# A change to a kernel

A Trainium2 kernel in raw Bass. Each change is traced through the code before it is run; then its result is given, and at the end why.

## The inputs

From the reference program:

~~~python
D_MODEL = 1024
BATCH = 1
SEQ = 1024
DEPTH = 2
DEC_BATCH = 8
DEC_SEQ = 1
PAST_LEN = 4096
PAGE_SIZE = 128
N_META = 16
N_A_LAYERS = DEPTH // 2
N_B_LAYERS = DEPTH - N_A_LAYERS
HG_HEADS = 8
HG_KDIM = 128
HG_VDIM = D_MODEL // HG_HEADS
HG_FDIM = HG_HEADS * HG_KDIM
HG_CHUNK = 64
LB_FLOOR = 1e-30
MLA_HEADS = 8
KV_LORA = 256
Q_LORA = 384
NOPE_DIM = 128
ROPE_DIM = 64
V_DIM = 128
ROPE_THETA = 10000.0
ATTN_SCALE = (NOPE_DIM + ROPE_DIM) ** -0.5
Q_BLOCK = 128
MASK_VALUE = -1e30
D_FF = 4 * D_MODEL
EPS = 1e-6
kernel_name = "yoco_hgrn2_mla_decoder_step"
~~~

The reference program's inputs, by name, type and shape:

~~~text
x_prompt: float32 [1, 1024, 1024]
x_sample: float32 [8, 1, 1024]
state_hgrn: float32 [1, 8, 8, 128, 128]
cache_ckv: float32 [320, 128, 256]
cache_krope: float32 [320, 128, 64]
page_table: int32 [8, 32]
meta_tokens: float32 [16, 1024]
norm_mix: float32 [2, 1024]
norm_mlp: float32 [2, 1024]
norm_final: float32 [1024]
hg_wq: float32 [1, 1024, 1024]
hg_wf: float32 [1, 1024, 1024]
hg_wi: float32 [1, 1024, 1024]
hg_wg: float32 [1, 1024, 1024]
hg_gnorm: float32 [1, 1024]
hg_wo: float32 [1, 1024, 1024]
hg_lower_bounds: float32 [1, 1024]
norm_kv: float32 [1024]
w_dkv: float32 [1024, 256]
kv_norm: float32 [256]
w_kr: float32 [1024, 64]
w_uk: float32 [256, 8, 128]
w_uv: float32 [256, 8, 128]
w_dq: float32 [1, 1024, 384]
q_norm: float32 [1, 384]
w_uq: float32 [1, 384, 8, 192]
w_o: float32 [1, 1024, 1024]
w_up: float32 [2, 1024, 4096]
w_down: float32 [2, 4096, 1024]
~~~

## The kernel

This version passes the check below. Parts that the changes do not touch are left out, as marked.

~~~python
from contextlib import ExitStack
import numpy as np
import concourse.bass as bass
from concourse import mybir
F32 = mybir.dt.float32
F32R = mybir.dt.float32r
I32 = mybir.dt.int32
ALU = mybir.AluOpType
ACT = mybir.ActivationFunctionType
AX = mybir.AxisListType
P = 128
D = 1024
# ... lines 13 to 20 left out
FULL = PROMPT // P
# ... lines 22 to 119 left out
def split_blocks(k, pool, count, widths=(WB, WB), first=0):
    nc, n0, per = k.nc, k.n_w + first, len(widths)
    assert n0 % 2 == 0 and per % 2 == 0 and count % per == 0
    with pool.Fori(0, count // per) as i:
        for j, width in enumerate(widths):
# ... lines 125 to 127 left out
            raw, high, low = (w[:, slot, 0:width] for w in (k.w_raw, k.w_hi, k.w_lo))
            nc.gpsimd.tensor_copy(high, raw).then_inc(k.w_hi_done, 1)
            pool.wait_ge(k.w_hi_done, n + 1)
            nc.gpsimd.tensor_tensor(low, raw, high, ALU.subtract).then_inc(k.w_split, 1)
def split_block(k, pool, n, width):
    nc, slot = k.nc, n % 2
    raw, high, low = (w[:, slot, 0:width] for w in (k.w_raw, k.w_hi, k.w_lo))
    pool.wait_ge(k.w_loaded[slot], (n // 2 + 1) * 16)
    pool.wait_ge(k.w_used, n + 1)
    nc.gpsimd.tensor_copy(high, raw).then_inc(k.w_hi_done, 1)
    pool.wait_ge(k.w_hi_done, n + 1)
    nc.gpsimd.tensor_tensor(low, raw, high, ALU.subtract).then_inc(k.w_split, 1)
def split_scaled(k, pool, n, width, gain, count):
    nc, slot = k.nc, n % 2
    raw, high, low = (w[:, slot, 0:KD * width] for w in (k.w_raw, k.w_hi, k.w_lo))
# ... lines 143 to 147 left out
    nc.gpsimd.tensor_copy(high, raw).then_inc(k.w_hi_done, 1)
    pool.wait_ge(k.w_hi_done, n + 1)
    nc.gpsimd.tensor_tensor(low, raw, high, ALU.subtract).then_inc(k.w_split, 1)
# ... lines 151 to 220 left out
def load_tokens(k):
# ... lines 222 to 224 left out
    with ExitStack() as mem:
# ... lines 226 to 229 left out
        first, last, consts, ident_in, filled = (k.sem(n) for n in (
            "x_first", "x_last", "consts", "ident_in", "filled"))
# ... lines 232 to 237 left out
        with nc.Block() as block:
# ... lines 239 to 248 left out
            def _(act):
                act.dma_start(k.ident[:, :], dr["ident"]).then_inc(ident_in, 16)
                for dst, src in small:
                    act.dma_start(dst[:, :] if dst.shape != src.shape else dst, src,
                                  allow_slow_non_contiguous=True).then_inc(consts, 16)
# ... lines 254 to 256 left out
                act.wait_ge(consts, 16 * len(small))
# ... lines 258 to 307 left out
UNIT_NAMES = ("v0 v1 i0 i1 v2 i2 i3 i4 i5 half whole0 whole1 k0 k1 k2 kv0 kv1 kv2 one0 one1 "
              "late o0 o1 o2 sums back0 back1 back2").split()
# ... lines 310 to 325 left out
def hgrn(k, w_out):
# ... lines 327 to 335 left out
    with ExitStack() as mem:
# ... lines 337 to 347 left out
        S = sb("S", [P, NT + 1, P])
# ... lines 349 to 361 left out
        consts = sem("consts")
# ... lines 363 to 382 left out
        with nc.Block() as block:
# ... lines 384 to 416 left out
            def _(pe):
# ... lines 418 to 443 left out
                def inner_scores(h, u, lhs, rhs, tail):
# ... lines 445 to 447 left out
                    if tail:
                        makers.append(lambda m: part(m, 0, FULL * SIDE, lhs, FULL * P, rhs, FULL * P, TAIL))
# ... lines 450 to 573 left out
            def _(act):
                for j in range(SIDES):
                    at = slice(j * SIDE, (j + 1) * SIDE)
                    act.dma_start(level_mask[at, :, :], dr["level_mask"][at, 0:INNER, at]).then_inc(consts, 16)
                for dst, src in ((lb[:, :, 0], dr["hg_lower_bounds"][0]), (g_head[:, :], dr["hg_gnorm"][0])):
                    act.dma_start(dst, src.rearrange("(t p) -> p t", p=P),
                                  allow_slow_non_contiguous=True).then_inc(consts, 16)
# ... lines 581 to 693 left out
                def high(head):
                    src = o_head[:, :] if head >= HEADS - 2 else o_back[:, head, :]
                    if head >= HEADS - 2:
                        act.wait_ge(o_ready, head + 1)
                    else:
                        act.wait_ge(back[head], 16)
                    nc.scalar.activation(k.xg_hi[:, head, :], src, ACT.Copy).then_inc(k.hi_ready, 1)
                h = HEADS - 1
                for slot in range(SLOTS):
                    rec(h, slot)
                    if slot == 0:
                        act.wait_ge(k.g_done, g_out0)
                        for head in EARLY_HEADS:
                            high(head)
                    elif slot == 1:
                        evac(h, 3)
                high(h)
                act.wait_ge(s_stored, 32 * HEADS + 32)
            @block.vector
            def _(dve):
# ... lines 714 to 726 left out
                dve.wait_ge(consts, (SIDES + 2) * 16)
# ... lines 728 to 1023 left out
        a_there, a_hi_there, a_ready = (k.sem(f"{n}{layer}") for n in ("a_there", "a_hi_there", "a_ready"))
# ... lines 1025 to 1178 left out
def latents(k, keys):
# ... lines 1180 to 1186 left out
    with ExitStack() as mem:
# ... lines 1188 to 1201 left out
        csq, csq_added, c_root, c_done, c_hi, kr_lin, roped, kr_hi, consts, tok_there = (
            k.sem("c_" + n) for n in ("sq", "added", "root", "done", "hi", "kr_lin", "roped", "kr_hi",
                                      "consts", "tok"))
        c_lin, cleared = k.sem("c_lin"), k.sem("c_cleared")
        with nc.Block() as block:
# ... lines 1207 to 1229 left out
            def _(act):
                act.wait_ge(cleared, 1)
                for at in (0, ROPE):
                    act.dma_start(keys.cos[at:at + ROPE, :], dr["cos"]).then_inc(consts, 16)
                    act.dma_start(keys.sin[at:at + ROPE, :], dr["sin"]).then_inc(consts, 16)
                    act.dma_start(keys.rot[at:at + ROPE, at:at + ROPE], dr["rot"]).then_inc(consts, 16)
                act.dma_start(g_c[:, :], dr["kv_norm"].rearrange("(t p) -> p t", p=P),
                              allow_slow_non_contiguous=True).then_inc(consts, 16)
# ... lines 1238 to 1261 left out
            def _(pe):
# ... lines 1263 to 1284 left out
                pe.wait_ge(consts, 112)
                turn_product(k, pe, (g0 + G_TURN, (g0 + G_TURN) % 2), rot, kr32, kr_lin, 1)
                product(4, G_Q1)
                g, outs, w = g0 + G_Q2, banks(k, (g0 + G_Q2) % 2), w_parts(k, 1, P)
                pe.wait_ge(k.w_split, w0 + 5 + 3)
                pe.wait_ge(k.g_free, g - 1)
                for t in range(KD):
                    last = products(nc, outs, w, x, (t,), KD)
                    if t == KD - 1:
                        last.then_inc(k.g_done, 1)
                    if t == 0:
                        free_block(k, pe, g)
                        pe.wait_ge(c_done, KC)
                        pe.wait_ge(roped, 1)
                    for i in range(2 * t, min(2 * t + 2, NT)):
                        turn_token_tile(i)
            @block.vector
            def _(dve):
                link = Chain(dve, k.dve_chain, k.n_dve)
                def take_query(t):
                    g = g0 + Q_AT[t]
                    dve.wait_ge(k.g_done, g + 1)
                    nc.vector.tensor_tensor(in3(q32[:, t, :]), tile(k, g % 2), in3(k.rstd[:, :]),
                                            ALU.mult).then_inc(k.g_free, 1)
                link(nc.vector.memset(keys.pick[:, :, :], 0.0))
                for c in range(NB):
                    link(nc.vector.memset(keys.pick[c * SIDE:(c + 1) * SIDE, c, :], 1.0 / SIDE))
                norm_dve_root(k, dve, sq[:, 0, :], k.rstd[:, :], nn0)
                for t in range(KC):
                    g = g0 + G_C + t
                    dve.wait_ge(k.g_done, g + 1)
                    nc.vector.tensor_tensor(in3(c32[:, t, :]), tile(k, g % 2), in3(k.rstd[:, :]),
                                            ALU.mult).then_inc(k.g_free, 1)
                    dve.wait_ge(k.g_free, g + 1)
                    dve.sem_inc(c_lin, 1)
                dve.wait_ge(csq, KC)
                link(nc.vector.tensor_tensor(sq[:, 0, :], sq[:, 0, :], sq[:, 1, :], ALU.add))
                dve.sem_inc(csq_added, 1)
                g = g0 + G_R
                dve.wait_ge(k.g_done, g + 1)
                nc.vector.tensor_tensor(in3(kr32[:, :]), tile(k, g % 2, ROPE), in3(k.rstd[0:ROPE, :]),
                                        ALU.mult).then_inc(k.g_free, 1)
                dve.wait_ge(k.g_free, g + 1)
                dve.sem_inc(kr_lin, 1)
                dve.wait_ge(c_root, 1)
                nc.vector.reciprocal(total[:, :], total[:, :]).then_inc(k.g_free, 1)
                dve.wait_ge(k.g_free, g0 + G_CN + 1)
                dve.wait_ge(consts, 112)
                for t in range(KC):
                    nc.vector.scalar_tensor_tensor(out=c32[:, t, :], in0=c32[:, t, :], scalar=g_c[:, t:t + 1],
                                                   in1=total[:, :], op0=ALU.mult,
                                                   op1=ALU.mult).then_inc(c_done, 1)
                take_query(0)
                dve.wait_ge(c_done, KC)
                link(nc.vector.tensor_copy(k.ckv_one[:, :, :], c32[:, :, SEQ:NTOK]))
                g = g0 + G_TURN
                dve.wait_ge(k.g_done, g + 1)
                rope_parts(k, link, dve, kr32[:, :], tile(k, g % 2, ROPE), cos, sin, sq[0:ROPE, 1, :],
                           kr32[:, :])
                nc.vector.tensor_copy(k.kr_one[:, :], kr32[:, SEQ:NTOK]).then_inc(k.g_free, 1)
                dve.sem_inc(roped, 1)
                for t in range(KC):
                    dve.wait_ge(c_hi, t + 1)
                    link(nc.vector.tensor_tensor(keys.c_lo[:, t, :], c32[:, t, :], keys.c_hi[:, t, :],
                                                 ALU.subtract))
                dve.wait_ge(kr_hi, 2)
                link(nc.vector.tensor_tensor(keys.kr_lo[0:ROPE, :], kr32[:, :], keys.kr_hi[0:ROPE, :],
                                             ALU.subtract))
                link(nc.vector.tensor_copy(keys.kr_lo[ROPE:P, :], keys.kr_lo[0:ROPE, :]))
                take_query(1)
                take_query(2)
                dve.wait_ge(k.g_free, g0 + N_G)
                k.n_dve = link.base + link.n
    k.n_w += 6
    k.n_scaled += 6
    k.n_g += N_G
    k.n_m += NT
    k.m_read = [m_read[b] + (NT + 1 - b) // 2 for b in range(2)]
    k.n_norm += 1
    k.n_stored += 96
# ... lines 1365 to 1370 stand in the diff
def between(s):
    h, step = s // FULL, s % FULL
    p = h // 2 + 1
    if h + 1 == HEADS:
        return (), ()
    q, kn = (lambda c: ("q", h + 1, c)), (lambda c: ("k", h + 1, c))
    v, rope, turn = (lambda c: ("v", p, c)), (lambda c: ("rope", p, c)), (lambda c: ("turn", p, c))
    if h % 2 == 0:
        table = (((q(0),), (q(1),)), ((q(2),), (kn(0),)), ((), (kn(1),)), ((v(0),), (v(1),)),
                 ((), ()), ((), ()), ((), (v(2),)), ((), (v(3),)))
        return table[step] if 2 * p < HEADS else tuple(tuple(x for x in side if x[0] != "v") for side in table[step])
    return ((((rope(0),), (rope(1),)), ((rope(2),), (q(0),)), ((turn(0),), (q(1),)), ((turn(1),), (turn(2),)),
             ((q(2),), (kn(0),)), ((kn(1),), ()), ((), ()), ((), ()))[step])
# ... lines 1384 to 1408 stand in the diff
        for a in range(-(-(unit(s)[1] + 1) // 4)):
            turn_at[s, a] = n_turns
            n_turns += 1
        if s % 4 == 0 and s:
            turn_at["o", s // 4 - 1] = n_turns
            n_turns += 1
    turn_at["o", UNITS // 4 - 1] = n_turns
    def turns(s):
        return [(turn_at[s, a // 4], range(a, min(a + 4, unit(s)[1] + 1))) for a in range(0, unit(s)[1] + 1, 4)]
    block_of = {("k", 0): 0, ("v", 0): 1, ("rope", 0): 2, ("q", 0): 3}
    for h in range(1, HEADS):
        block_of["q", h] = 4 + 6 * ((h - 1) // 2) + (0 if h % 2 else 4)
        block_of["k", h] = block_of["q", h] + 1
        if h % 2 and h + 1 < HEADS:
            block_of["v", (h + 1) // 2] = block_of["q", h] + 2
            block_of["rope", (h + 1) // 2] = block_of["q", h] + 3
    n_blocks = len(block_of)
    last_piece = {("q", NB - 1), ("k", 1), ("v", 3), ("rope", NB - 1)}
    cq = {"hi": k.xg_hi, "lo": k.xg_lo}
    ckv = {"hi": keys.c_hi, "lo": keys.c_lo}
    w_of = {"hi": k.w_hi, "lo": k.w_lo}
    qn = [{"hi": k.xg_hi[:, 3 + b, :], "lo": k.xg_lo[:, 3 + b, :]} for b in range(2)]
    kn = [{"hi": k.xg_hi[:, 5 + b, :], "lo": k.xg_lo[:, 5 + b, :]} for b in range(2)]
    qr = [k.xg_hi[:, 7, :], k.xg_lo[:, 7, :]]
    kr = (keys.kr_lo[:, :], keys.kr_hi[:, :])
    flat = k.G[:, :, :, :].rearrange("p a b n -> p (a b) n")
    with ExitStack() as mem:
        def sb(name, shape, dt=F32):
            return mem.enter_context(nc.sbuf_tensor(name, shape, dt))
        assert nc.sbuf_base == keys.end
        v = sb("a_v", [P, 2, FULL, 2 * P])
        prob = sb("prob", [P, 2, SEQ])
        pt = sb("a_pt", [P, FULL, P])
        o_rows = sb("a_o_rows", [P, 4, P])
        o_head = sb("a_o_head", [P, 2, 4 * P])
        cq_sq = nc.alloc_sbuf_tensor_at("a_cq_sq", [P, 2, T], F32, offset=keys.end + CQ_SQ_AT)
        qr32 = sb("a_qr32", [P, T])
        q32 = sb("a_q32", [P, 2, TC])
        turned = sb("a_turned", [P, TC])
        causal = sb("causal", [P, P])
        root_rows = turned[0:NB * SIDE, :]
        top, bottom, total, share = (sb("a_" + n, [P, 4]) for n in ("top", "bottom", "total", "share"))
        def sem(n):
            return k.sem("a_" + n)
        consts, rope_half = sem("consts"), sem("rope_half")
        piece_done, piece_out = sem("piece_done"), sem("piece_out")
        hi_there, low_there, roped = sem("hi_there"), sem("low_there"), sem("roped")
        scored, max_there, exp_there = sem("scored"), sem("max"), sem("exp")
        turn_done, turn_out = sem("turn_done"), sem("turn_out")
        valued, o_there = sem("valued"), sem("o_there")
        summed, rooted, inverted, back, back_out = (sem(n) for n in ("summed", "rooted", "inverted", "back", "back_out"))
        def cq_of(t):
            return keys.q32[:, t, :]
        def cq_gain(t):
            return k.g_q[:, t:t + 1]
        def cq_square(t):
            return cq_sq[:, t % 2, :]
        o_stored = [sem("o_stored0"), sem("o_stored1")]
        def cols(c, n=TC):
            return slice(c * n, (c + 1) * n)
        def slot(s):
            return k.G[:, :, :, :].rearrange("p a b n -> p (a b n)")[:, (s % 2) * 1024:(s % 2 + 1) * 1024]
        def bank(x):
            n = number[x]
            return flat[:, FIRST_BANKS[n] if n < len(FIRST_BANKS) else FILL_BANK, :]
        def before_in_bank(x):
            n = number[x]
            at = list(FIRST_BANKS) + [FILL_BANK] * (len(pieces) - len(FIRST_BANKS))
            return max([j + 1 for j in range(n) if at[j] == at[n]], default=0)
        with nc.Block() as block:
            @block.sync
            def _(sp):
                def load_q(b, h):
                    load_block(k, sp, w0 + b, b % 2, KQ, NOPE,
                               w_uq[:, h, 0:NOPE].rearrange("(t p) n -> p t n", p=P))
                def load_k(b, h):
                    load_block(k, sp, w0 + b, b % 2, KC, P, w_uk[:, h, :].rearrange("(t p) n -> p t n", p=P))
                def load_v(b, p):
                    load_block(k, sp, w0 + b, b % 2, KC, 2 * P,
                               w_uv[:, 2 * p:2 * p + 2, :].rearrange("(t p) o n -> p t (o n)", p=P))
                def load_rope(b, p):
                    sp.wait_ge(k.w_split, w0 + b + 1)
                    dst = k.w_raw[:, b % 2, 0:KQ * P].rearrange("p (t o n) -> p t o n", t=KQ, n=ROPE)
                    for a, there in enumerate((rope_half, k.w_loaded[b % 2])):
                        sp.dma_start(dst[:, :, a, :], w_uq[:, 2 * p + a, NOPE:NOPE + ROPE].rearrange(
                            "(t p) n -> p t n", p=P)).then_inc(there, 16)
                        if a == 0:
                            sp.wait_ge(rope_half, (p + 1) * 16)
                load_rope(2, 0)
                load_q(3, 0)
                for h in range(1, HEADS):
                    if h % 2 == 0:
                        load_rope(block_of["rope", h // 2], h // 2)
                    load_q(block_of["q", h], h)
                    load_k(block_of["k", h], h)
                    if h % 2 and h + 1 < HEADS:
                        load_v(block_of["v", (h + 1) // 2], (h + 1) // 2)
                sp.wait_ge(k.w_split, w0 + n_blocks + 2)
                w_kv = k.w_raw[:, :, :].rearrange("p a n -> p (a n)").rearrange("p (t h n) -> p t h n", t=KC, n=P)
                sp.dma_start(w_kv, w_uk.rearrange("(t p) h n -> p t h n", p=P)).then_inc(k.uk_in, 16)
            @block.gpsimd
            def _(pool):
                for b, width in ((1, KC * 2 * P), (2, KQ * P), (3, KQ * P)):
                    split_block(k, pool, w0 + b, width)
                split_blocks(k, pool, 18, (KQ * P, KC * P, KC * 2 * P, KQ * P, KQ * P, KC * P), first=4)
                split_blocks(k, pool, 2, (KQ * P, KC * P), first=22)
            @block.tensor
            def _(pe):
                def q_piece(x, w_slot):
                    _, h, c = x
                    return products(nc, [bank(x)[:, 0:TC]], w_parts(k, w_slot, P),
                                    lambda part, t, _: cq[part][:, t, cols(c)], range(KQ), KQ)
                def k_piece(x, w_slot):
                    _, h, c = x
                    return products(nc, [bank(x)], w_parts(k, w_slot, P),
                                    lambda part, t, _: ckv[part][:, t, cols(c, KEY_COLS_1)], range(KC), KC)
                def v_piece(x, w_slot):
                    _, p, c = x
                    for a in range(2):
                        j = 2 * c + a
                        last = products(nc, [bank(x)[:, a * 2 * P:(a + 1) * 2 * P]],
                                        lambda part, t: ckv[part][:, t, j * P:(j + 1) * P],
                                        lambda part, t, _: w_of[part][:, w_slot, t * 2 * P:(t + 1) * 2 * P],
                                        range(KC), KC)
                    return last
                def turn_piece(x):
                    _, p, c = x
                    pe.wait_ge(piece_out, number["rope", p, c] + 1)
                    return nc.tensor.matmul(bank(x)[:, 0:TC], keys.rot[:, :], qr32[:, cols(c)], start=True, stop=True)
                def piece(x):
                    pe.wait_ge(piece_out, before_in_bank(x))
                    kind = x[0]
                    if kind == "turn":
                        last = turn_piece(x)
                    else:
                        b = block_of[kind, x[1]]
                        if x[2] == 0:
                            pe.wait_ge(k.w_split, w0 + b + 3)
                        last = {"q": q_piece, "rope": q_piece, "k": k_piece, "v": v_piece}[kind](x, b % 2)
                    last.then_inc(piece_done, 1)
                def scores(s):
                    h, i = unit(s)
                    b, q, n_keys = h % 2, cols(i, P), (i + 1) * P
                    if s >= 2:
                        pe.wait_ge(exp_there, s - 1)
                    if i == ORDER_ROWS[0]:
                        pe.wait_ge(piece_out, number["k", h, 1] + 1)
                    for a in range(0, n_keys, 512):
                        at = slice(a, min(a + 512, n_keys))
                        for x, y in ORDER:
                            nc.tensor.matmul(slot(s)[:, at], qn[b][x][:, q], kn[b][y][:, at],
                                             start=((x, y) == ORDER[0]), stop=False)
                        for y in range(2):
                            ins = nc.tensor.matmul(slot(s)[:, at], qr[b][:, q], kr[y][:, at], start=False, stop=(y == 1))
                    ins.then_inc(scored, 1)
                def turn_probs(s):
                    pe.wait_ge(exp_there, s + 1)
                    for g, tiles in turns(s):
                        if g >= 2:
                            pe.wait_ge(turn_out, g - 1)
                        for x, j in enumerate(tiles):
                            ins = pe.transpose(k.M[:, g % 2, cols(x, P)], prob[:, s % 2, cols(j, P)], k.ident[:, :])
                        ins.then_inc(turn_done, 1)
                def turn_out_rows(r):
                    g = turn_at["o", r]
                    pe.wait_ge(o_there, 4 * r + 4)
                    pe.wait_ge(turn_out, g - 1)
                    for x in range(4):
                        ins = pe.transpose(k.M[:, g % 2, cols(x, P)], o_rows[:, x, :], k.ident[:, :])
                    ins.then_inc(turn_done, 1)
                def values(s):
                    h, i = unit(s)
                    pe.wait_ge(turn_out, turns(s)[-1][0] + 1)
                    pe.wait_ge(o_there, s)
                    if s % (2 * FULL) == 0:
                        pe.wait_ge(piece_out, number["v", h // 2, 3] + 1)
                    for j in range(i + 1):
# ... lines 1586 to 1592 stand in the diff
                    piece(x)
                pe.wait_ge(k.sq_added, sq0 + KQ)
                for c in range(NB):
                    last = nc.tensor.matmul(k.M[c * SIDE:(c + 1) * SIDE, 0, 0:TC], k.ones[:, 0:SIDE],
                                            qr32[:, cols(c)], start=True, stop=True)
                last.then_inc(summed, 1)
                pe.wait_ge(k.x_ready, x0 + KQ)
                for x in FIRST_ROPE:
                    piece(x)
                pe.wait_ge(inverted, 1)
                for c in range(NB):
                    if c == 2:
# ... lines 1605 to 1611 stand in the diff
                scores(1)
                for s in range(UNITS):
                    after_scores, after_values = between(s)
                    turn_probs(s)
                    if s + 2 < UNITS:
                        scores(s + 2)
                    if s % 4 == 0 and s:
                        turn_out_rows(s // 4 - 1)
                    for x in after_scores:
                        piece(x)
                    values(s)
                    for x in after_values:
                        piece(x)
                turn_out_rows(UNITS // 4 - 1)
            @block.scalar
            def _(act):
                act.dma_start(causal[:, :], dr["causal"]).then_inc(consts, 16)
                def high(x):
                    kind, h, c = x
                    if h >= 2:
                        act.wait_ge(scored, FULL * (h - 1))
                    if kind == "q":
                        act.wait_ge(piece_out, number[x] + 1)
                        nc.scalar.activation(qn[h % 2]["hi"][:, cols(c)], q32[:, c % 2, :], ACT.Copy).then_inc(hi_there, 1)
                    elif kind == "k":
                        act.wait_ge(piece_done, number[x] + 1)
                        nc.scalar.activation(kn[h % 2]["hi"][:, cols(c, KEY_COLS_1)], bank(x), ACT.Copy).then_inc(hi_there, 1)
                def split_high(h):
                    at = slice((h % 2) * ROPE, (h % 2 + 1) * ROPE)
                    act.wait_ge(roped, h // 2 + 1)
                    if h >= 2:
                        act.wait_ge(scored, FULL * (h - 1))
                    nc.scalar.activation(qr[h % 2][at, :], qr32[at, :], ACT.Copy).then_inc(hi_there, 1)
                def exps(s):
                    n_keys = (unit(s)[1] + 1) * P
                    act.wait_ge(max_there, s + 1)
                    if s >= 2:
                        act.wait_ge(turn_done, turns(s - 2)[-1][0] + 1)
                    nc.scalar.activation(prob[:, s % 2, 0:n_keys], slot(s)[:, 0:n_keys], ACT.Exp,
                                         bias=bottom[:, s % 4:s % 4 + 1], scale=ATTN_SCALE,
                                         accum_out=total[:, s % 4:s % 4 + 1]).then_inc(exp_there, 1)
                def copy_turned(s):
                    if s:
                        act.wait_ge(valued, s)
                    for g, tiles in turns(s):
                        n = len(tiles)
                        act.wait_ge(turn_done, g + 1)
                        nc.scalar.activation(pt[:, tiles[0]:tiles[0] + n, :],
                                             k.M[:, g % 2, 0:n * P].rearrange("p (j n) -> p j n", n=P),
                                             ACT.Copy).then_inc(turn_out, 1)
                def copy_rows(r):
                    g = turn_at["o", r]
                    act.wait_ge(turn_done, g + 1)
                    if r >= 2:
                        act.wait_ge(o_stored[r % 2], r // 2 * 16)
                    nc.scalar.activation(o_head[:, r % 2, :], k.M[:, g % 2, :], ACT.Copy).then_inc(turn_out, 1)
                def store_rows(r):
                    act.wait_ge(turn_out, turn_at["o", r] + 1)
                    act.dma_start(scratch[r // 2, :, cols(r % 2, 4 * P)], o_head[:, r % 2, :]).then_inc(o_stored[r % 2], 16)
                for t in range(KQ):
                    norm_act_tile(k, act, t, cq_of, cq_gain, cq_square, k.xg_hi, sq0)
                for x in FIRST_K:
                    high(x)
                act.wait_ge(summed, 1)
                nc.scalar.activation(root_rows, k.M[0:NB * SIDE, 0, 0:TC], ACT.Sqrt, bias=k.eps[0:NB * SIDE, 0:1],
                                     scale=1.0 / QL).then_inc(rooted, 1)
# ... lines 1678 to 1686 stand in the diff
                    after_scores, after_values = between(s)
                    copy_turned(s)
                    if s % 4 == 0 and s:
                        copy_rows(s // 4 - 1)
                    for x in after_scores:
                        if x[0] in "qk":
                            high(x)
                    if s + 2 < UNITS:
                        exps(s + 2)
                    if s % 4 == 0 and s:
                        store_rows(s // 4 - 1)
                    for x in after_values:
                        if x[0] in "qk":
# ... lines 1700 to 1707 stand in the diff
                    act.wait_ge(o_stored[b], HEADS * 16)
            @block.vector
            def _(dve):
                link = Chain(dve, k.dve_chain, k.n_dve)
                def freed(x):
                    if (x[0], x[2]) in last_piece:
                        dve.sem_inc(k.w_used, 1)
                def q_out(x):
                    _, h, c = x
                    at = q32[:, c % 2, :]
                    dve.wait_ge(piece_done, number[x] + 1)
                    nc.vector.tensor_tensor(at, bank(x)[:, 0:TC], k.rstd[:, cols(c)], ALU.mult).then_inc(piece_out, 1)
                    freed(x)
                    dve.wait_ge(piece_out, number[x] + 1)
                    if c == NB - 1:
                        nc.vector.tensor_copy(k.q_one[:, h, :], at[:, SEQ - c * TC:NTOK - c * TC])
                    dve.wait_ge(hi_there, high_at[x])
                    nc.vector.tensor_tensor(qn[h % 2]["lo"][:, cols(c)], at, qn[h % 2]["hi"][:, cols(c)], ALU.subtract)
                def k_out(x):
                    _, h, c = x
                    at = cols(c, KEY_COLS_1)
                    dve.wait_ge(hi_there, high_at[x])
                    nc.vector.tensor_tensor(kn[h % 2]["lo"][:, at], bank(x), kn[h % 2]["hi"][:, at],
                                            ALU.subtract).then_inc(piece_out, 1)
                    freed(x)
                def v_out(x):
                    _, p, c = x
                    dve.wait_ge(piece_done, number[x] + 1)
                    if p >= 2:
                        dve.wait_ge(valued, 2 * FULL * (p - 1))
                    nc.vector.tensor_copy(v[:, p % 2, 2 * c:2 * c + 2, :].rearrange("p a n -> p (a n)"),
                                          bank(x)).then_inc(piece_out, 1)
                    freed(x)
                def rope_out(x):
                    _, p, c = x
                    dve.wait_ge(piece_done, number[x] + 1)
                    nc.vector.tensor_tensor(qr32[:, cols(c)], bank(x)[:, 0:TC], k.rstd[:, cols(c)],
                                            ALU.mult).then_inc(piece_out, 1)
                    freed(x)
                def turn_out_piece(x):
                    _, p, c = x
                    at = cols(c)
                    dve.wait_ge(piece_done, number[x] + 1)
                    nc.vector.tensor_tensor(turned[:, :], bank(x)[:, 0:TC], keys.sin[:, at], ALU.mult).then_inc(piece_out, 1)
                    link(nc.vector.tensor_tensor(qr32[:, at], qr32[:, at], keys.cos[:, at], ALU.mult))
                    link(nc.vector.tensor_tensor(qr32[:, at], qr32[:, at], turned[:, :], ALU.add))
                    if c == NB - 1:
                        dve.sem_inc(roped, 1)
                        for a in range(2):
                            nc.vector.tensor_copy(k.qr_one[:, 2 * p + a, :], qr32[a * ROPE:(a + 1) * ROPE, SEQ:NTOK])
                def split_low(h):
                    at, other = (slice(a * ROPE, (a + 1) * ROPE) for a in (h % 2, 1 - h % 2))
                    dve.wait_ge(hi_there, high_at["split", h, 0])
                    nc.vector.tensor_tensor(qr[h % 2][other, :], qr32[at, :], qr[h % 2][at, :],
                                            ALU.subtract).then_inc(low_there, 1)
                def out(x):
                    {"q": q_out, "k": k_out, "v": v_out, "rope": rope_out, "turn": turn_out_piece}[x[0]](x)
                def maxima(s):
                    i = unit(s)[1]
                    b = slice(s % 4, s % 4 + 1)
                    own = slot(s)[:, cols(i, P)]
                    dve.wait_ge(scored, s + 1)
                    link(nc.vector.tensor_tensor(own, own, causal[:, :], ALU.add))
                    link(nc.vector.reduce_max(top[:, b], slot(s)[:, 0:(i + 1) * P], AX.X))
                    nc.vector.tensor_scalar(bottom[:, b], top[:, b], -ATTN_SCALE, None, ALU.mult).then_inc(max_there, 1)
                def rows_out(s):
                    b = slice(s % 4, s % 4 + 1)
                    dve.wait_ge(exp_there, s + 1)
                    link(nc.vector.reciprocal(share[:, b], total[:, b]))
                    dve.wait_ge(valued, s + 1)
                    if s % 4 == 0 and s:
# ... lines 1779 to 1785 stand in the diff
                    out(x)
# ... lines 1787 to 1795 stand in the diff
                    after_scores, after_values = between(s)
                    if s + 2 < UNITS:
                        maxima(s + 2)
                    for x in after_scores:
                        out(x)
                    rows_out(s)
                    for x in after_values:
# ... lines 1803 to 1810 stand in the diff
    k.n_x += KQ
SPAN = 4
CHUNKS = 2
TILES = PAGES // CHUNKS
GROUPS_1 = TILES // SPAN
RING = 4
TURNED = 6
LANE = 32
KEY_COLS = SPAN * KV
PAIR_COLS = SPAN * P
EARLY = SEQ // (SPAN * P)
def spans_of(n):
    return [n] if n < EARLY else [EARLY + (n - EARLY) * GROUPS_1 + j for j in range(GROUPS_1)]
def chunk_of(u):
    return u if u < EARLY else EARLY + (u - EARLY) // GROUPS_1
def sample_attention(k, scratch):
    nc, dr = k.nc, k.dram
    every = DEC * CHUNKS
    steps = EARLY + every
    with ExitStack() as mem:
        def sb(name, shape, dt=F32):
            return mem.enter_context(nc.sbuf_tensor(name, shape, dt))
        pages = sb("pages", [P, RING, TILES * KV])
        ropes = sb("ropes", [P, RING, TILES * ROPE])
        turned = sb("keys_turned", [P, TURNED, KEY_COLS])
        ropes_turned = sb("ropes_turned", [P, TURNED // 2, PAIR_COLS])
        w_uv = sb("s_w_uv", [P, KC, HEADS, P])
        w_kv = k.w_raw[:, :, :].rearrange("p a n -> p (a n)").rearrange("p (t h n) -> p t h n", t=KC, n=P)
        spare_hi = nc.alloc_sbuf_tensor_at("spare_hi", [P, 2 * WB], F32, offset=k.w_hi_at)[:, :]
        spare_lo = nc.alloc_sbuf_tensor_at("spare_lo", [P, 2 * WB], F32, offset=k.w_lo_at)[:, :]
        uk_turned = spare_hi.rearrange("p (a n) -> p a n", n=P)
        q_all = k.rstd[:, 0:DEC * (KC + 2) * LANE].rearrange("p (b t n) -> p b t n", b=DEC, n=LANE)
        prob = sb("one_prob", [P, SPAN * P])
        pt = sb("one_pt", [P, SPAN, P])
        o_all = sb("o_all", [P, every, KV])
        tops, sums, weight_t = (sb("one_" + n, [P, CHUNKS, DEC]) for n in ("tops", "sums", "weight_t"))
        bottom = sb("one_bottom", [P, 2])
        lane = sb("lane", [P, HEADS])
        weight = sb("one_weight", [P, every, HEADS])
        own = sb("own", [DEC, KV])
        own_cross = sb("own_cross", [DEC, DEC, HEADS])
        own_score, own_share = (sb("own_" + n, [DEC, HEADS]) for n in ("score", "share"))
        own_weight = sb("own_weight", [DEC, DEC, HEADS])
        m_row, l_row = (sb(n, [DEC, CHUNKS, SPAN, LANE]) for n in ("m_row", "l_row"))
        m_top, l_all = (sb(n, [DEC, LANE]) for n in ("m_top", "l_all"))
        o_lat = spare_hi[:, 0:KC * HEADS * ONE].rearrange("p (t h n) -> p t h n", t=KC, n=ONE)
        o_one = sb("o_one", [P, HEADS, T - SEQ])
        parts = EARLY + 1
        c_rows = pages[:, RING - 1, 0:NT * KV].rearrange("p (t n) -> p t n", n=KV)
        kr_rows = ropes[:, RING - 1, 0:NT * ROPE]
        o_tail = spare_lo[:, 0:parts * KV].rearrange("p (a n) -> p a n", n=KV)
        tail_q, tail_qr = (spare_lo[:, at:at + 2 * P].rearrange("p (a n) -> p a n", n=P) for at in (768, 1024))
        tail_pt, tail_prob = spare_lo[0:TAIL, 1280:1280 + P], spare_lo[:, 1408:1408 + TAIL]
        late = sb("late", [P, TAIL])
        tail_tops, tail_sums, tail_weight = (sb("tail_" + n, [P, parts]) for n in ("tops", "sums", "weight"))
        tail_stat = sb("tail_stat", [P, 4])
        def sem(n):
            return k.sem("s_" + n)
        page_in = [sem(f"page_in{j}") for j in range(RING)]
        uv_in, own_in, cleared, rows_in, late_in = (sem(n) for n in ("uv_in", "own_in", "cleared", "rows_in", "late_in"))
        uk_done, uk_out, ql_done, ql_out = (sem(n) for n in ("uk_done", "uk_out", "ql_done", "ql_out"))
        own_done, own_out = sem("own_done"), sem("own_out")
        tail_q_out, tail_topped, tail_exped = sem("tail_q_out"), sem("tail_topped"), sem("tail_exped")
        tail_pt_done, tail_pt_out, tail_valued = sem("tail_pt_done"), sem("tail_pt_out"), sem("tail_valued")
        tail_rest, tail_weighed, tail_summed, tail_lat = (sem("tail_" + n) for n in ("rest", "weighed", "summed", "lat"))
        span_done = sem("span_done")
        span_out = [sem("span_out0"), sem("span_out1")]
        pair_done, pair_out = sem("pair_done"), sem("pair_out")
        scored, topped, exped = sem("scored"), sem("topped"), sem("exped")
        pt_done, pt_out = sem("pt_done"), sem("pt_out")
        valued, o_out = sem("valued"), sem("o_out")
        stat_done, stat_out, row_done, row_exp = (sem(n) for n in ("stat_done", "stat_out", "row_done", "row_exp"))
        w_done, w_out = sem("w_done"), sem("w_out")
        lat_done, lat_out = sem("lat_done"), sem("lat_out")
        last_done, last_out, written = sem("last_done"), sem("last_out"), sem("written")
        flat = k.G[:, :, :, :].rearrange("p a b n -> p (a b n)")
        S, T_BANK = k.M[:, 0, :], k.M[:, 1, :]
        R = flat[:, 4 * 512:5 * 512]
        O = flat[:, 5 * 512:6 * 512].rearrange("p (c n) -> p c n", c=CHUNKS)
# ... lines 1890 to 2273 left out
def finish(k):
# ... lines 2275 to 2278 left out
    with ExitStack() as mem:
# ... lines 2280 to 2283 left out
        stored, y_there, consts, summed, rooted = (k.sem("y_" + n) for n in (
            "stored", "there", "consts", "summed", "rooted"))
# ... lines 2286 to 2289 left out
        with nc.Block() as block:
# ... lines 2291 to 2303 left out
            def _(act):
                act.dma_start(gain[:, :], dr["norm_final"].unsqueeze(0).broadcast_to([P, D])).then_inc(consts, 16)
# ... lines 2306 to 2323 left out
            def _(dve):
                link = Chain(dve, k.dve_chain, k.n_dve)
                dve.wait_ge(consts, 16)
# ... lines 2327 to 2397 left out
~~~

## The check

Each version is built for the chip and then run in the instruction-level simulator with its race detector on. The run must end, and the outputs must be finite and agree with the reference within bounds. A version can fail by a data race, a semaphore race, a deadlock, NaN or inf, wrong values, a read of memory that it has not written, or a refusal by the build. The simulator fills memory that was never written with NaN and refuses most reads of bytes that still belong to an earlier tile.

## Change 1, to the kernel above

~~~diff
--- before.py
+++ after.py
@@ -1365,6 +1365,7 @@
 ORDER_ROWS = (3, 0, 2, 1, 7, 4, 6, 5)
 UNITS = HEADS * FULL
 KEY_COLS_1 = 512
+SPLIT_STEP = 4
 O_BANK, FILL_BANK = 4, 5
 def unit(s):
     return s // FULL, ORDER_ROWS[s % FULL]
@@ -1384,25 +1385,34 @@
 FIRST_K = tuple(("k", 0, c) for c in range(2))
 FIRST_V = tuple(("v", 0, c) for c in range(4))
 FIRST_ROPE, FIRST_Q, FIRST_TURN = (tuple((kind, 0, c) for c in range(NB)) for kind in ("rope", "q", "turn"))
-FIRST = FIRST_K + FIRST_V + FIRST_ROPE + FIRST_Q + FIRST_TURN
-FIRST_BANKS = (0, 1, 2, 3, 5, 4, 0, 1, 2, 3, 5, 4, 0, 1, 2)
+FIRST = FIRST_K + FIRST_V + FIRST_ROPE + FIRST_Q[:1] + FIRST_TURN + FIRST_Q[1:]
+FIRST_BANKS = (0, 1, 2, 3, 5, 4, 0, 1, 2, 3, 0, 1, 2, 5, 4)
 def prompt_attention(k, keys, scratch):
     nc, dr = k.nc, k.dram
     w0, sq0, x0 = k.n_w, k.n_sq, k.n_x
     assert w0 % 2 == 0 and k.w_held
     w_uq, w_uk, w_uv = dr["w_uq"][0], dr["w_uk"], dr["w_uv"]
     pieces = list(FIRST)
+    split_after = {}
     for s in range(UNITS):
         pieces += [x for side in between(s) for x in side]
+        if s % (2 * FULL) == SPLIT_STEP:
+            split_after[s] = s // FULL + 1
     number = {x: n for n, x in enumerate(pieces)}
     highs = []
-    for x in pieces:
+    def list_high(x):
         if x[0] in "qk":
             highs.append(x)
         if x[0] == "turn" and x[2] == NB - 1:
             highs.append(("split", 2 * x[1], 0))
-        if x[0] == "q" and x[1] % 2 and x[2] == 1:
-            highs.append(("split", x[1], 0))
+    for x in FIRST:
+        list_high(x)
+    for s in range(UNITS):
+        for side in between(s):
+            for x in side:
+                list_high(x)
+        if s in split_after:
+            highs.append(("split", split_after[s], 0))
     high_at = {x: n + 1 for n, x in enumerate(highs)}
     turn_at, n_turns = {}, 0
     for s in range(UNITS):
@@ -1586,7 +1596,6 @@
                         ins = nc.tensor.matmul(flat[:, O_BANK, 0:P], pt[:, j, :], v[:, h // 2 % 2, j, cols(h % 2, P)],
                                                start=(j == 0), stop=(j == i))
                     ins.then_inc(valued, 1)
-                pe.wait_ge(consts, 16)
                 pe.sem_inc(k.w_used, 1)
                 k.w_held = False
                 for x in FIRST_K + FIRST_V:
@@ -1605,7 +1614,7 @@
                         pe.wait_ge(back_out, 1)
                     nc.tensor.matmul(k.M[:, (c + 1) % 2, 0:TC], keys.pick[:, c, :], root_rows,
                                      start=True, stop=True).then_inc(back, 1)
-                for x in FIRST_Q + FIRST_TURN:
+                for x in FIRST_Q[:1] + FIRST_TURN + FIRST_Q[1:]:
                     piece(x)
                 pe.wait_ge(low_there, 1)
                 scores(0)
@@ -1678,9 +1687,10 @@
                 for c in range(NB):
                     act.wait_ge(back, c + 1)
                     nc.scalar.activation(k.rstd[:, cols(c)], k.M[:, (c + 1) % 2, 0:TC], ACT.Copy).then_inc(back_out, 1)
-                for x in FIRST_Q:
+                high(FIRST_Q[0])
+                split_high(0)
+                for x in FIRST_Q[1:]:
                     high(x)
-                split_high(0)
                 exps(0)
                 exps(1)
                 for s in range(UNITS):
@@ -1700,8 +1710,8 @@
                             high(x)
                         if x[0] == "turn" and x[2] == NB - 1:
                             split_high(2 * x[1])
-                        if x[0] == "q" and x[1] % 2 and x[2] == 1:
-                            split_high(x[1])
+                    if s in split_after:
+                        split_high(split_after[s])
                 copy_rows(UNITS // 4 - 1)
                 store_rows(UNITS // 4 - 1)
                 for b in range(2):
@@ -1779,7 +1789,6 @@
                         dve.wait_ge(turn_done, turn_at["o", s // 4 - 1] + 1)
                     nc.vector.tensor_scalar(o_rows[:, unit(s)[1] % 4, :], flat[:, O_BANK, 0:P], share[:, b], None,
                                             ALU.mult).then_inc(o_there, 1)
-                dve.wait_ge(consts, 16)
                 for t in range(KQ):
                     norm_dve_tile(k, dve, t, cq_of, cq_gain, cq_square, k.xg_hi, k.xg_lo, qr32[:, :], sq0, x0)
                 for x in FIRST_K + FIRST_V:
@@ -1787,9 +1796,10 @@
                 dve.wait_ge(rooted, 1)
                 nc.vector.reciprocal(root_rows, root_rows).then_inc(inverted, 1)
                 dve.wait_ge(back_out, NB)
-                for x in FIRST_ROPE + FIRST_Q + FIRST_TURN:
+                for x in FIRST_ROPE + FIRST_Q[:1] + FIRST_TURN + FIRST_Q[1:]:
                     out(x)
                 split_low(0)
+                dve.wait_ge(consts, 16)
                 maxima(0)
                 maxima(1)
                 for s in range(UNITS):
@@ -1803,8 +1813,8 @@
                         out(x)
                         if x[0] == "turn" and x[2] == NB - 1:
                             split_low(2 * x[1])
-                        if x[0] == "q" and x[1] % 2 and x[2] == 1:
-                            split_low(x[1])
+                    if s in split_after:
+                        split_low(split_after[s])
                 k.n_dve = link.base + link.n
     k.n_w += n_blocks
     k.n_sq += KQ
~~~

### Trace

1. Hunks in order.
- Adds `SPLIT_STEP = 4`.
- Reorders `FIRST` to q0, turns, q1, q2, and changes `FIRST_BANKS`. `split_after` and `list_high` rebuild `highs`, hence `high_at`. This touches `number`, the banks of `flat`, and the counts of `piece_done`, `piece_out` and `hi_there`.
- PE drops `pe.wait_ge(consts, 16)` ahead of the first pieces.
- PE issues q0, turns, q1, q2.
- ACT does high q0, `split_high(0)`, then high q1 and q2.
- ACT moves the odd heads' `split_high` to the end of the units in `split_after`.
- DVE drops its early `consts` wait, issues the first outputs in the new order, and waits on `consts` before `maxima(0)`.
- DVE moves the odd heads' `split_low` in the same way (touching `qr`, `qr32` and `low_there`).

2. Banks of the first pieces. Numbers: k 0,1; v 2..5; rope 6,7,8; q0 9; turns 10,11,12; q1 13; q2 14. Their banks are 0,1 / 2,3,5,4 / 0,1,2 / 3 / 0,1,2 / 5 / 4. `piece` waits `piece_out` at `before_in_bank(x)`: turn 10 waits for 7 (rope0 out of bank 0), q0 waits for 4 (v1), q1 for 5 (v2), and q2 for 6 (v3). Every predecessor's output is therefore counted. `turn_piece` also waits for `number["rope", p, c] + 1`, which is 7, 8 and 9. The reuse is ordered.

3. Can `values(0)` write bank 4 (`O_BANK`) while q2 is still being read there? `values(0)` itself waits only for `piece_out` 6. However, PE earlier passes `pe.wait_ge(low_there, 1)`. On DVE `split_low(0)` follows `out(q2)`, and `q_out` has also waited for `piece_out` 15. So q2's read of bank 4 precedes PE's start of scores. The same wait covers score slots 0 and 1 (banks 0 to 3).

4. First-head high counts. `highs` begins k0, k1, q0, split 0, q1, q2, giving counts 1 to 6. ACT runs the two k highs, `high(FIRST_Q[0])`, `split_high(0)`, then q1 and q2: the same order. A deadlock would need ACT stuck on `roped` 1 while DVE waits for a later high. DVE waits for `hi_there` 3 in q0, which ACT has already given, then runs the turns and increments `roped`, then needs 5. No cycle exists. `q32[:, 0, :]` is overwritten by q2 only after q0's low part ran on the same engine, which itself waited for q0's high.

5. `turned` aliases `root_rows`. The turns now come earlier, but still after `dve.wait_ge(back_out, NB)`, and `back_out` follows the `pick` matmuls that read `root_rows`. Ordered.

6. Moved `consts` waits. `causal` is read only in `maxima`, and `dve.wait_ge(consts, 16)` stands before `maxima(0)`. The printed PE code reads no `causal`: its transposes use `k.ident`, loaded in an earlier section. Nothing opens here.

7. Later high order. `s % 16 == 4` selects s = 4, 20, 36, 52 with heads 1, 3, 5, 7. The loop over the units appends the split after both sides of that unit, and ACT calls `split_high` after its `after_values` loop. Counts agree. Even heads keep their place after turn 2.

8. Lifetime of `qr32`. For head 1 the split reads rows 64:128 at s = 4. The next `rope_out` is at s = 8, later on DVE. DVE has waited for the high in `split_low(1)`, so ACT's read is done too. For head 3, `split_high(3)` waits `scored` 16, so units 8..15 have finished reading `qr[1]`. The overwrite side holds.

9. Is the new `qr[1]` ready when PE reads it? PE reads `qr[b][:, q]`, all 128 partitions, in `scores(8)`, issued in the trip s = 6 by `scores(s + 2)`. Its waits are `exp_there` >= 7 (`s - 1`) and, since `i == ORDER_ROWS[0]`, `piece_out` >= `number["k", 1, 1] + 1`. For head 0 the table places q0 and q1 at step 0, q2 and k0 at step 1, k1 at step 2. The removed lines ran `split_low(1)` right after q1, ahead of k1's output on DVE, so the k1 wait stood behind it. Now k1's `piece_out` comes at s = 2 and `split_low(1)` at s = 4, so that wait no longer covers the low half.

10. Does another PE wait cover it? Orders used:
- DVE at s = 4: `maxima(6)`, `rows_out(4)`, `split_low(1)`. Then s = 5: `maxima(7)`, `rows_out(5)`.
- ACT at s = 4: `copy_turned(4)`, `copy_rows(0)`, `exps(6)`, `store_rows(0)`, `split_high(1)`. Then s = 5: `copy_turned(5)`, `exps(7)`.
- PE at s = 5: `turn_probs(5)`, `scores(7)`, `values(5)`. Then s = 6: `turn_probs(6)`, `scores(8)`.

`exp_there` 7 comes from `exps(6)`, which needs `max_there` 7 from `maxima(6)`; both precede the splits. `values(5)` waits `o_there` 5, which is `rows_out(4)`, still ahead of `split_low(1)`. It also waits for the `turn_out` of unit 5, produced by `copy_turned(5)`; that follows `split_high(1)` on ACT's FIFO queue, so the high half at partitions 64:128 is covered. `copy_turned(5)` itself waits only on `valued` 5 and `turn_done`, both PE counts.

11. Remaining candidates. `turn_probs(6)` needs `exp_there` 7 and at most the copies of unit 5. Steps 4 and 5 of the table are `((), ())`, so no `piece_out` wait lies between. In the loop `turn_out_rows` runs only at s % 4 == 0. The first PE waits that imply `split_low(1)` are those for the `turn_out` of unit 6 and `o_there` 6 in `values(6)`, then `exp_there` 8 in `turn_probs(7)` and `scores(9)`, all after `scores(8)`. `low_there` is incremented by the split, but PE waits on it only once, for 1. The write `qr[1][0:64]` by DVE and PE's read in `scores(8)` therefore have no order. The Trainium skill's overview page says engines run in parallel and meet only through semaphores, so timing is no order.

12. Middle and last trips. At s = 20 `split_low(3)` races `scores(24)` at s = 22 in the same way; s = 52 and `scores(56)` likewise. For head 6 the v pieces are dropped from the table, which adds no wait.

13. Weighing. The first-piece reordering, the `consts` move and the count changes close. One fault remains: the low half of the odd head's rope query is written by DVE with no semaphore path to PE's read. In time DVE will probably finish first, since PE still goes through `copy_turned(5)`, `values(5)` and `turn_probs(6)`; wrong numbers are thus less likely than a report. The race detector should flag the unordered write and read of `xg_lo[:, 7, :]`, first at `scores(8)`.

Verdict before the run: it fails with a data race (chance of passing: 6 in 100).

### Result

The version failed with a data race.

~~~text
RaceCondition: Single-core race (core 0)
READ(xg_lo_a) without proper synchronization with prior op WRITE(xg_lo_a) which is DVE instruction #925, but this READ is only synchronized with DVE instructions through #924.
Prior Instruction I-10549 : DVE TensorTensor wait:S[a_hi_there]>=12 out=[dt.float32r@xg_lo_a_set+7350:[[8400, 64], [1, 1050]]] in=[dt.float32@a_qr32_set+67200:[[1050, 64], [1, 1050]], dt.float32r@xg_lo_a_set+544950:[[8400, 64], [1, 1050]]] op=AluOpType.subtract  update:S[a_low_there]++1
Current Instruction I-7817 :  PE Matmult out=[dt.float32@G_set:[[3072, 128], [1, 512]]] in=[dt.float32r@kr_lo_set:[[1050, 128], [1, 512]], dt.float32r@xg_lo_a_set+7734:[[8400, 128], [1, 128]]] start_tensor_calc=False stop_tensor_calc=False tile_size=(128, 128) tile_position=(0, 0) 
~~~

## Trying a fix

Steps 9 to 11 found this. Write #925, which waits `hi_there` 12, is `split_low(1)`; the read at 7734 = 7 * 1050 + 384 is row 3 in `scores(8)`. PE must wait `low_there` >= `h + 1` at each head's first scores, which covers heads 3, 5 and 7 too.

~~~diff
--- before.py
+++ after.py
@@ -1564,4 +1564,5 @@
                     if i == ORDER_ROWS[0]:
                         pe.wait_ge(piece_out, number["k", h, 1] + 1)
+                        pe.wait_ge(low_there, h + 1)
                     for a in range(0, n_keys, 512):
                         at = slice(a, min(a + 512, n_keys))
~~~

DVE runs `split_low` in head order, once per head, so count `h + 1` means head `h` is split; its low write had waited for the high half. The risk is a deadlock, but `split_low(1)` at s = 4 needs only `values(4)` and earlier PE work, ahead of `scores(8)` in trip 6. Even heads split at s = 11, 27, 43, before trips 14, 30, 46. A second fault hidden in left-out lines is the remaining risk. Chance of passing: 93 in 100.

The patched version passed the check.

The pass confirms that odd heads' splits now have an order to PE, with no deadlock; no hunk was tested alone, and the patched version was not run on a chip. The patch cures the fault and gives up no part of the change. "PE must wait ... at each head's first scores" is too wide: head 0 has the old wait for 1, and heads 2, 4 and 6 split before their k1 output, so only odd heads needed it.

## Why change 1 failed

A wait on a semaphore covers only the instruction that makes the increment it counts and the work ordered before that instruction. Before the change, head 1's k1 output followed the split on DVE, so `pe.wait_ge(piece_out, number["k", h, 1] + 1)` stood for the split as well. A chip is exposed too: the Trainium skill's overview page says engines run in parallel and meet only through semaphores, so a late DVE would leave PE stale rows. Stale values were not run.

The trace in hindsight. Steps 9 to 11 decided it, and they hold. Step 3's sentence that `values(0)` "waits only for `piece_out` 6" is not true to the letter: it also waits for `turn_out`. Step 13's remark that DVE "will probably finish first" was a timing guess, not shown by any run. Step 12's repeats, for heads 3 and 7, are not in the failing run's report; the `h + 1` of the patched version covers them, and head 5, which step 12 does not name. Its pass also agrees, in the simulator, with steps 2 to 8: first-piece banks, high counts, moved `consts` waits and `qr32` lifetime.

To carry over. When a producer is moved later on its engine, find every consumer that was covered only through a later increment on that engine, and check that some increment for which the consumer waits, directly or through another engine, is still ordered after the producer in its new place.
